# Ordering the first gate projections before the layer-B memory-attention and gating phase

A Trainium2 kernel in raw Bass, reviewed for correctness before it was run.

## The reference

~~~python
import math
import jax
import jax.numpy as jnp
from jax import lax
import numpy as np
D_MODEL = 1024
BATCH = 1
SEQ = 1024
DEPTH = 2
DEC_BATCH = 8
DEC_SEQ = 4
PAST_LEN = 512
PAGE_SIZE = 128
HEAD_DIM = 128
N_MIXERS = 2
DIL_GROUPS = ((128, 1), (512, 4), (2048, 16))
N_GROUPS = len(DIL_GROUPS)
HEADS_PER_GROUP = 4
N_HEADS_A = N_GROUPS * HEADS_PER_GROUP
WIDTH_A_QKV = N_HEADS_A * HEAD_DIM
WIDTH_A_OUT = HEADS_PER_GROUP * HEAD_DIM
N_MEM = 256
MEM_HEADS = 4
WIDTH_MEM = MEM_HEADS * HEAD_DIM
N_HEADS_B = 8
WIDTH_B = N_HEADS_B * HEAD_DIM
CONV_W = 4
CHUNK = 64
BRANCH_A = WIDTH_A_OUT + WIDTH_MEM
BRANCH_B = WIDTH_B + WIDTH_MEM
IN_A = 3 * WIDTH_A_QKV + WIDTH_MEM + BRANCH_A
IN_B = 3 * WIDTH_B + 2 * N_HEADS_B + WIDTH_MEM + BRANCH_B
N_LAYERS_A = (DEPTH + 1) // 2
N_LAYERS_B = DEPTH // 2
N_BUCKETS = 32
MAX_EXACT = N_BUCKETS // 2
MAX_DIST = 2048
EPS = 1e-6
NEG = -1e30
SCALE = HEAD_DIM ** -0.5
kernel_name = 'dilated_swa_gated_delta_hybrid_step'
def rmsnorm(x, w):
    xf = x.astype(jnp.float32)
    y = xf * lax.rsqrt(jnp.mean(xf * xf, axis=-1, keepdims=True) + EPS)
    return (y * w.astype(jnp.float32)).astype(x.dtype)
def l2norm(x):
    return x * lax.rsqrt(jnp.sum(x * x, axis=-1, keepdims=True) + EPS)
def rel_bucket(dist):
    df = jnp.maximum(dist, 1).astype(jnp.float32)
    large = MAX_EXACT + (jnp.log(df / MAX_EXACT) / math.log(MAX_DIST / MAX_EXACT)
                         * (N_BUCKETS - MAX_EXACT)).astype(jnp.int32)
    return jnp.where(dist < MAX_EXACT, dist, jnp.minimum(large, N_BUCKETS - 1))
def mem_attend(q, mk, mv):
    s = jnp.einsum('bthe,bmhe->bhtm', q, mk).astype(jnp.float32) * SCALE
    p = jax.nn.softmax(s, axis=-1).astype(mv.dtype)
    return jnp.einsum('bhtm,bmhe->bthe', p, mv)
def dilated_group_prompt(q, k, v, dil, win, bias_tab):
    B, T, H, hd = q.shape
    nb = win // dil
    span = nb * dil
    Tp = -(-T // span) * span
    nblk = Tp // span
    pad = ((0, 0), (0, Tp - T), (0, 0), (0, 0))
    qb, kb, vb = [jnp.pad(a, pad).reshape(B, nblk, nb, dil, H, hd) for a in (q, k, v)]
    def with_prev(a):
        prev = jnp.pad(a, ((0, 0), (1, 0), (0, 0), (0, 0), (0, 0), (0, 0)))[:, :-1]
        return jnp.concatenate([prev, a], axis=2)
    kk, vv = with_prev(kb), with_prev(vb)
    i = jnp.arange(nb)[:, None]
    j = jnp.arange(2 * nb)[None, :]
    dsub = i + nb - j
    band = (dsub >= 0) & (dsub <= nb)
    blk = jnp.arange(nblk)[:, None, None]
    valid = band[None] & ((blk * nb + j[None] - nb) >= 0)
    bias = bias_tab[rel_bucket(jnp.maximum(dsub, 0) * dil)].astype(jnp.float32)
    s = jnp.einsum('bnirhe,bnjrhe->bnrhij', qb, kk).astype(jnp.float32) * SCALE
    s = s + bias.transpose(2, 0, 1)
    s = jnp.where(valid[None, :, None, None], s, NEG)
    lse = jax.nn.logsumexp(s, axis=-1)
    p = jnp.exp(s - lse[..., None]).astype(v.dtype)
    o = jnp.einsum('bnrhij,bnjrhe->bnirhe', p, vv).reshape(B, Tp, H, hd)[:, :T]
    lse = lse.transpose(0, 1, 4, 2, 3).reshape(B, Tp, H)[:, :T]
    return o, lse
def dilated_group_sample(q, k, v, kbuf, vbuf, dil, win, bias_tab):
    B, T, H, hd = q.shape
    L = kbuf.shape[1]
    kc = jnp.concatenate([kbuf, k], axis=1)
    vc = jnp.concatenate([vbuf, v], axis=1)
    nk = win // dil + 1
    jd = jnp.arange(nk) * dil
    pos = PAST_LEN + jnp.arange(T)[:, None] - jd[None]
    idx = pos - (PAST_LEN - L)
    valid = (pos >= 0) & (idx >= 0)
    idx = jnp.clip(idx, 0, L + T - 1)
    kg = kc[:, idx]
    vg = vc[:, idx]
    bias = bias_tab[rel_bucket(jd)].astype(jnp.float32)
    s = jnp.einsum('bthe,btjhe->bthj', q, kg).astype(jnp.float32) * SCALE + bias.T
    s = jnp.where(valid[None, :, None, :], s, NEG)
    lse = jax.nn.logsumexp(s, axis=-1)
    p = jnp.exp(s - lse[..., None]).astype(v.dtype)
    o = jnp.einsum('bthj,btjhe->bthe', p, vg)
    keep = min(win, L + T)
    return o, lse, kc[:, L + T - keep:], vc[:, L + T - keep:]
def layer_a(h, mem_k, mem_v, w_in, w_out, rel_bias, bufs):
    B, T, _ = h.shape
    proj = h @ w_in
    q, k, v, qm, z = jnp.split(proj, [WIDTH_A_QKV, 2 * WIDTH_A_QKV, 3 * WIDTH_A_QKV,
                                      3 * WIDTH_A_QKV + WIDTH_MEM], axis=-1)
    q, k, v = [a.reshape(B, T, N_GROUPS, HEADS_PER_GROUP, HEAD_DIM) for a in (q, k, v)]
    outs, lses, new_bufs = [], [], []
    for g, (win, dil) in enumerate(DIL_GROUPS):
        bias_g = rel_bias[:, g * HEADS_PER_GROUP:(g + 1) * HEADS_PER_GROUP]
        if bufs is None:
            o, l = dilated_group_prompt(q[:, :, g], k[:, :, g], v[:, :, g], dil, win, bias_g)
            keep = min(win, T)
            nkb, nvb = k[:, T - keep:, g], v[:, T - keep:, g]
        else:
            o, l, nkb, nvb = dilated_group_sample(q[:, :, g], k[:, :, g], v[:, :, g],
                                                  bufs[2 * g], bufs[2 * g + 1], dil, win, bias_g)
        outs.append(o)
        lses.append(l)
        new_bufs.extend([nkb, nvb])
    alpha = jax.nn.softmax(jnp.stack(lses, axis=0), axis=0)
    o = jnp.einsum('gbth,gbthe->bthe', alpha.astype(h.dtype), jnp.stack(outs, axis=0))
    om = mem_attend(qm.reshape(B, T, MEM_HEADS, HEAD_DIM), mem_k, mem_v)
    branch = jnp.concatenate([o.reshape(B, T, WIDTH_A_OUT), om.reshape(B, T, WIDTH_MEM)], axis=-1)
    return (branch * jax.nn.silu(z)) @ w_out, new_bufs
def to_chunks(a, C, N):
    B, T = a.shape[:2]
    a = jnp.pad(a, [(0, 0), (0, N * C - T)] + [(0, 0)] * (a.ndim - 2))
    a = a.reshape((B, N, C) + a.shape[2:])
    return a.transpose((1, 0, 3, 2) + tuple(range(4, a.ndim)))
def gated_delta(q, k, v, g, beta, S0):
    B, T, H, dk = q.shape
    dv = v.shape[-1]
    C = min(CHUNK, T)
    N = -(-T // C)
    qc, kc, vc = to_chunks(q, C, N), to_chunks(k, C, N), to_chunks(v, C, N)
    gc = jnp.cumsum(to_chunks(g, C, N), axis=-1)
    bc = to_chunks(beta, C, N)
    tri = jnp.tril(jnp.ones((C, C), dtype=bool))
    strict = jnp.tril(jnp.ones((C, C), dtype=bool), -1)
    diff = gc[..., :, None] - gc[..., None, :]
    decay = jnp.where(tri, jnp.exp(jnp.where(tri, diff, 0.0)), 0.0)
    kb = kc * bc[..., None]
    lmat = jnp.where(strict, jnp.einsum('nbhik,nbhjk->nbhij', kb, kc) * decay, 0.0)
    rhs = jnp.concatenate([vc * bc[..., None], kb * jnp.exp(gc)[..., None]], axis=-1)
    sol = lax.linalg.triangular_solve(lmat, rhs, left_side=True, lower=True, unit_diagonal=True)
    u, w = sol[..., :dv], sol[..., dv:]
    aqk = jnp.einsum('nbhik,nbhjk->nbhij', qc, kc) * decay
    qg = qc * jnp.exp(gc)[..., None]
    g_last = gc[..., -1]
    kdec = kc * jnp.exp(g_last[..., None] - gc)[..., None]
    def step(S, xs):
        u_i, w_i, aqk_i, qg_i, kdec_i, gl_i = xs
        v_new = u_i - jnp.einsum('bhck,bhkv->bhcv', w_i, S)
        o_i = jnp.einsum('bhck,bhkv->bhcv', qg_i, S) + jnp.einsum('bhij,bhjv->bhiv', aqk_i, v_new)
        S = S * jnp.exp(gl_i)[..., None, None] + jnp.einsum('bhck,bhcv->bhkv', kdec_i, v_new)
        return S, o_i
    S, o = lax.scan(step, S0, (u, w, aqk, qg, kdec, g_last))
    o = o.transpose(1, 0, 3, 2, 4).reshape(B, N * C, H, dv)[:, :T]
    return o, S
def layer_b(h, mem_k, mem_v, w_in, conv_w, a_log, dt_bias, o_norm_w, w_out, conv_state, delta_state):
    B, T, _ = h.shape
    proj = h @ w_in
    qkv, b, a, qm, z = jnp.split(proj, [3 * WIDTH_B, 3 * WIDTH_B + N_HEADS_B,
                                        3 * WIDTH_B + 2 * N_HEADS_B,
                                        3 * WIDTH_B + 2 * N_HEADS_B + WIDTH_MEM], axis=-1)
    if conv_state is None:
        prefix = jnp.zeros((B, CONV_W - 1, 3 * WIDTH_B), qkv.dtype)
    else:
        prefix = conv_state.astype(qkv.dtype)
    xpad = jnp.concatenate([prefix, qkv], axis=1)
    conv = xpad[:, 0:T] * conv_w[0]
    for wi in range(1, CONV_W):
        conv = conv + xpad[:, wi:wi + T] * conv_w[wi]
    new_conv = xpad[:, T:]
    conv = jax.nn.silu(conv).astype(jnp.float32)
    q, k, v = [c.reshape(B, T, N_HEADS_B, HEAD_DIM) for c in jnp.split(conv, 3, axis=-1)]
    q = l2norm(q) * SCALE
    k = l2norm(k)
    beta = jax.nn.sigmoid(b.astype(jnp.float32))
    g = -jnp.exp(a_log.astype(jnp.float32)) * jax.nn.softplus(a.astype(jnp.float32)
                                                              + dt_bias.astype(jnp.float32))
    if delta_state is None:
        S0 = jnp.zeros((B, N_HEADS_B, HEAD_DIM, HEAD_DIM), jnp.float32)
        sdt = h.dtype
    else:
        S0 = delta_state.astype(jnp.float32)
        sdt = delta_state.dtype
    o, S = gated_delta(q, k, v, g, beta, S0)
    o = rmsnorm(o, o_norm_w).astype(h.dtype).reshape(B, T, WIDTH_B)
    om = mem_attend(qm.reshape(B, T, MEM_HEADS, HEAD_DIM), mem_k, mem_v).reshape(B, T, WIDTH_MEM)
    branch = jnp.concatenate([o, om], axis=-1) * jax.nn.silu(z)
    return branch @ w_out, new_conv, S.astype(sdt)
def setup_inputs(seed: int = 0) -> dict:
    key = jax.random.key(seed)
    ks = iter(jax.random.split(key, 32))
    def nrm(shape, scale):
        return jax.random.normal(next(ks), shape, jnp.float32) * scale
    def win(g):
        return (N_LAYERS_A, DEC_BATCH, min(DIL_GROUPS[g][0], PAST_LEN), HEADS_PER_GROUP, HEAD_DIM)
    mem_shape = (DEPTH, DEC_BATCH, N_MEM, MEM_HEADS, HEAD_DIM)
    dt = jnp.exp(jax.random.uniform(next(ks), (N_LAYERS_B, N_HEADS_B), jnp.float32,
                                    math.log(1e-3), math.log(1e-1)))
    return {
        'x_prompt': nrm((BATCH, SEQ, D_MODEL), 1.0),
        'x_sample': nrm((DEC_BATCH, DEC_SEQ, D_MODEL), 1.0),
        'cache_win_k0': nrm(win(0), 1.0),
        'cache_win_v0': nrm(win(0), 1.0),
        'cache_win_k1': nrm(win(1), 1.0),
        'cache_win_v1': nrm(win(1), 1.0),
        'cache_win_k2': nrm(win(2), 1.0),
        'cache_win_v2': nrm(win(2), 1.0),
        'state_conv': nrm((N_LAYERS_B, DEC_BATCH, CONV_W - 1, 3 * WIDTH_B), 1.0),
        'state_delta': nrm((N_LAYERS_B, DEC_BATCH, N_HEADS_B, HEAD_DIM, HEAD_DIM), 0.1),
        'cache_mem_k': nrm(mem_shape, 1.0),
        'cache_mem_v': nrm(mem_shape, 1.0),
        'mem_prompt': nrm((BATCH, N_MEM, D_MODEL), 1.0),
        'norm_w': 1.0 + nrm((DEPTH, D_MODEL), 0.02),
        'final_norm_w': 1.0 + nrm((D_MODEL,), 0.02),
        'rel_bias': nrm((N_BUCKETS, N_HEADS_A), 0.5),
        'w_in_a': nrm((N_LAYERS_A, D_MODEL, IN_A), D_MODEL ** -0.5),
        'w_out_a': nrm((N_LAYERS_A, BRANCH_A, D_MODEL), BRANCH_A ** -0.5),
        'w_in_b': nrm((N_LAYERS_B, D_MODEL, IN_B), D_MODEL ** -0.5),
        'conv_w': nrm((N_LAYERS_B, CONV_W, 3 * WIDTH_B), CONV_W ** -0.5),
        'a_log': jnp.log(jax.random.uniform(next(ks), (N_LAYERS_B, N_HEADS_B), jnp.float32, 1.0, 16.0)),
        'dt_bias': jnp.log(jnp.expm1(dt)),
        'o_norm_w': 1.0 + nrm((N_LAYERS_B, HEAD_DIM), 0.02),
        'w_out_b': nrm((N_LAYERS_B, BRANCH_B, D_MODEL), BRANCH_B ** -0.5),
        'w_mem_kv': nrm((DEPTH, D_MODEL, 2 * WIDTH_MEM), D_MODEL ** -0.5),
    }
def reference(x_prompt, x_sample, cache_win_k0, cache_win_v0, cache_win_k1, cache_win_v1,
              cache_win_k2, cache_win_v2, state_conv, state_delta, cache_mem_k, cache_mem_v,
              mem_prompt, norm_w, final_norm_w, rel_bias, w_in_a, w_out_a, w_in_b, conv_w,
              a_log, dt_bias, o_norm_w, w_out_b, w_mem_kv):
    xp, xs = x_prompt, x_sample
    Bp = x_prompt.shape[0]
    p_win = [[] for _ in range(2 * N_GROUPS)]
    s_win = [[] for _ in range(2 * N_GROUPS)]
    p_conv, p_delta, s_conv, s_delta, p_mk, p_mv = [], [], [], [], [], []
    for i in range(DEPTH):
        li = i // N_MIXERS
        hp = rmsnorm(xp, norm_w[i])
        hs = rmsnorm(xs, norm_w[i])
        mkv = jnp.einsum('bmd,de->bme', mem_prompt, w_mem_kv[i])
        mk_p = mkv[..., :WIDTH_MEM].reshape(Bp, N_MEM, MEM_HEADS, HEAD_DIM)
        mv_p = mkv[..., WIDTH_MEM:].reshape(Bp, N_MEM, MEM_HEADS, HEAD_DIM)
        p_mk.append(mk_p)
        p_mv.append(mv_p)
        if i % N_MIXERS == 0:
            yp, bp = layer_a(hp, mk_p, mv_p, w_in_a[li], w_out_a[li], rel_bias, None)
            ys, bs = layer_a(hs, cache_mem_k[i], cache_mem_v[i], w_in_a[li], w_out_a[li], rel_bias,
                             (cache_win_k0[li], cache_win_v0[li], cache_win_k1[li],
                              cache_win_v1[li], cache_win_k2[li], cache_win_v2[li]))
            for n in range(2 * N_GROUPS):
                p_win[n].append(bp[n])
                s_win[n].append(bs[n])
        else:
            yp, cp, dp = layer_b(hp, mk_p, mv_p, w_in_b[li], conv_w[li], a_log[li], dt_bias[li],
                                 o_norm_w[li], w_out_b[li], None, None)
            ys, cs, ds = layer_b(hs, cache_mem_k[i], cache_mem_v[i], w_in_b[li], conv_w[li],
                                 a_log[li], dt_bias[li], o_norm_w[li], w_out_b[li],
                                 state_conv[li], state_delta[li])
            p_conv.append(cp)
            p_delta.append(dp)
            s_conv.append(cs)
            s_delta.append(ds)
        xp = xp + yp
        xs = xs + ys
    y_prompt = rmsnorm(xp, final_norm_w)
    y_sample = rmsnorm(xs, final_norm_w)
    return (y_prompt, y_sample,
            jnp.stack(p_win[0]), jnp.stack(p_win[1]), jnp.stack(p_win[2]),
            jnp.stack(p_win[3]), jnp.stack(p_win[4]), jnp.stack(p_win[5]),
            jnp.stack(p_conv), jnp.stack(p_delta), jnp.stack(p_mk), jnp.stack(p_mv),
            jnp.stack(s_win[0]), jnp.stack(s_win[1]), jnp.stack(s_win[2]),
            jnp.stack(s_win[3]), jnp.stack(s_win[4]), jnp.stack(s_win[5]),
            jnp.stack(s_conv), jnp.stack(s_delta))
_drawn_inputs = setup_inputs
def setup_inputs(seed=0):
    import zlib
    import numpy as np
    out = dict(_drawn_inputs(seed))
    spreads = {}
    factors = {}
    for name, (base, spread) in spreads.items():
        noise = np.random.default_rng([zlib.crc32(name.encode()), seed]).standard_normal(out[name].shape)
        drawn = base * np.exp(spread * noise) if base else spread * noise
        out[name] = jnp.asarray(drawn.astype(out[name].dtype))
    for name, factor in factors.items():
        out[name] = (out[name] * factor).astype(out[name].dtype)
    return out
~~~

## The kernel before

This version failed with a data race:

~~~text
RaceCondition: Single-core race (core 0)
READ(arena) without proper synchronization with prior op WRITE(arena) which is Activation instruction #999, but this READ is only synchronized with Activation instructions through #998.
Prior Instruction I-16800 : ACT Activation wait:S[b_piece_done]>=53 out=[dt.float32@arena_set+36066:[[52900, 128], [1, 352]]] in=[dt.float32@bank1_set:[[512, 128], [1, 352]], 0, 1, 0] func=ActivationFunctionType.Silu  update:S[b_piece_read]++1
Current Instruction I-20835 :  PL TensorTensor out=[dt.float32@arena_set+11296:[[52900, 128], [1, 1024]]] in=[dt.float32@arena_set+11296:[[52900, 128], [1, 1024]], dt.float32@arena_set+35714:[[52900, 128], [1, 1024]]] op=AluOpType.mult  update:S[m_gated]++1
~~~

Parts that the change does not touch are left out, as marked.

~~~python
import math
from contextlib import ExitStack
import numpy as np
import concourse.bass as bass
from concourse import mybir
from concourse.alu_op_type import AluOpType as ALU
F32 = mybir.dt.float32
ACT = mybir.ActivationFunctionType
AX = mybir.AxisListType.X
P = 128
D = 1024
KD = D // P
SEQ = 1024
NT = SEQ // P
NB, DT = 8, 4
NS = NB * DT
TOK = SEQ + NS
E = 128
H = 4
GROUPS = ((128, 1), (512, 4), (2048, 16))
PAST = 512
QKV_A = 3 * H * E
HB = 8
WB = HB * E
NMEM = 256
CW = 4
NBUCKET = 32
EPS = 1e-6
NEG = -1e30
SCALE = E ** -0.5
OW = E + 2
PART = TOK // 3
TAIL = SEQ - 2 * PART
RING = 4
LEVELS = 7
# ... lines 36 to 84 left out
NMATS = M_HSEL + 1
# ... lines 86 to 88 left out
class Chain:
    def __init__(self, nc, eng, name):
        self.eng, self.sem, self.n = eng, nc.alloc_semaphore(name), 0
# ... lines 92 to 95 left out
class Ring:
    def __init__(self, nc, tile, block_of):
        self.slots, self.block_of, self.begun = tile, block_of, 0
        self.loaded = [nc.alloc_semaphore(f"weights_loaded{i}") for i in range(RING)]
        self.used = nc.alloc_semaphore("weights_used")
# ... lines 101 to 108 left out
def build(nc, ins, outs):
# ... lines 110 to 114 left out
    dram = lambda name, shape: nc.dram_tensor(name, shape, F32, kind="Internal").ap()
# ... lines 116 to 121 left out
    sb = nc.alloc_sbuf_tensor("arena", [P, size], F32)
# ... lines 123 to 139 left out
    NMB = 8
    B0 = NMB
    NSTAGE = 4 * H
    BM = B0 + 3 * NSTAGE
# ... lines 144 to 156 left out
    M_BLOCKS = [(0, 0), (0, 1), (0, 2), (0, 3), (1, 0), (1, 1), (1, 2), (2, 0), (2, 1), (1, 3), (3, 0), (3, 1),
                (2, 2), (2, 3), (3, 2), (3, 3)]
    M_AT = {x: n for n, x in enumerate(M_BLOCKS)}
# ... lines 160 to 183 left out
    bank = [nc.alloc_psum_tensor(f"bank{i}", [P, 512], F32) for i in range(8)]
    copies = nc.alloc_semaphore("copies")
    stored = {n: nc.alloc_semaphore(f"stored_{n}") for n in (
        "mem", "kv", "new_rows", "x1", "state", "conv", "sample_states0", "sample_states1", "y0", "y1")}
    gate_in = nc.alloc_semaphore("gate_inputs")
    w_out_in = [nc.alloc_semaphore(f"w_out_in{l}") for l in range(2)]
    w_out_late = nc.alloc_semaphore("w_out_late")
    phase_sems = []
    def sem(name):
        phase_sems.append(nc.alloc_semaphore(name))
# ... lines 194 to 215 left out
    WO_EARLY = (0, 1, 2, 7)
    const_in, tab_in, mats_in = (nc.alloc_semaphore(n) for n in ("const_in", "tab_in", "mats_in"))
    NTAB = 3 + H
# ... lines 219 to 222 left out
    NCOPY = 6 * NB // 2
# ... lines 224 to 227 left out
    XT = NT + 1
    TILES = [XT, XT + 1] + list(range(XT))
# ... lines 230 to 244 left out
    FRONT = [("tile", XT), ("tile", XT + 1), ("block", 0), ("block", 1), ("tile", 0), ("tile", 1), ("block", 2),
# ... lines 246 to 252 left out
    tab_row, tab_out = nc.alloc_semaphore("table_row"), nc.alloc_semaphore("table_out")
    tab_copied, b2_set = nc.alloc_semaphore("table_copied"), nc.alloc_semaphore("b2_set")
# ... lines 255 to 441 left out
    PIECES = [(0, 0), (0, 1), (1, 0), (1, 1), (2, 0), (2, 1), (0, 2), (1, 2), (2, 2)]
    EARLY, NEARLY = 5, 3
    A_TILES = list(range(NT - 1)) + [NT, NT - 1]
# ... lines 445 to 447 left out
    NC, NPRE = 11, 16
    BEGIN = 20
    SETS = ((win_sources(ck0, ck1, ck2), win_sources(cv0, cv1, cv2), 3), (mem_sources(cmk, 0), mem_sources(cmv, 0), 2))
    tiles = [[(b, c) for g in range(nset) for b in range(NB) for c in range(len(kc_)) if kc_[c][1] == g]
             for kc_, _, nset in SETS]
    NTL = [len(t) for t in tiles]
# ... lines 454 to 473 left out
    ldp = [nc.alloc_semaphore(f"cache_ready{n}") for n in range(NPRE)]
# ... lines 475 to 502 left out
    Z = [[Z_small[0], Z_wide, Z_small[1]], [Z_mem[:, 0:NB, :], Z_mem[:, NB:2 * NB, :]]]
# ... lines 504 to 510 left out
    ENT = (14, 14, 16, 12)
    EBASE = (0, 14, 28, 44, 56)
# ... lines 513 to 528 left out
    PARTS = [(j, k) for j in range(1, 9) for k in range(KD)]
    TURNS = (6, 6, 8, 0)
    FIRST = [max(n - 2, 0) for n in TURNS]
# ... lines 532 to 911 left out
    SMAX, SNORM = {("key", 1, 1): 0, ("val", 0, 1): 1}, {("key", 1, 5): 0, ("val", 0, 5): 1}
    SEXP = {("key", 1, 3): 0, ("val", 0, 3): 1}
# ... lines 914 to 943 left out
    WORDER = list(WO_EARLY) + [k for k in range(8) if k not in WO_EARLY]
# ... lines 945 to 951 left out
    NUNIT = 16 * NT
    LAST_SPLIT = 1 + max(nth[loads[n][:2]] for n in home_of if home_of[n][0] >= 7 and loads[n][2])
    LAST = BEGIN + NUNIT
# ... lines 955 to 961 left out
    SQ_AT, NM_AT, TURN_AT, EV_AT = 1, 2, 6, 8
    early_done = sem("wa_first_projections")
    S_ROW, LAST_ROW = NT - 1, NT
    U0 = 16 * (NT - 1)
    U_SUMS, U_TURN, U_OUT, U_PARTS, U_COPIES, U_FOLD = (U0 + n for n in (1, 2, 4, 5, 7, 9))
    U_ADD, U_SQ, U_NORM, U_HALF, U_XT, U_EV = (U0 + n for n in (10, 11, 12, 13, 14, 15))
# ... lines 968 to 1362 left out
    AT, MT = (take(NT, P) for _ in range(2))
    LT = take(4, P)
# ... lines 1365 to 1368 left out
    X = [None] + [sb_row.rearrange("p (c e) -> p c e", e=32) for sb_row in
# ... lines 1370 to 1377 left out
    S = take(2, P)
    cst = take(24, NB * (CW - 1))
    cwT = take(CW, 24)
    NG = 66
# ... lines 1382 to 1384 left out
    MQ, ZM = (rbase + 16100, rbase + TOK), (rbase + 16100 + TOK, rbase + 3 * TOK)
# ... lines 1386 to 1388 left out
    ZO = ((rbase, rbase + 2 * TOK), (rbase + 6 * TOK, rbase + 7 * TOK))
# ... lines 1390 to 1403 left out
    GR = ((0, 4), (4, 8))
    NPB = 9
    NWB = 5
    NG_ = 2 * HB
    RSLOT = {0: (0, "a"), 1: (0, "b"), 2: (0, "c"), 4: (1, "a"), 5: (1, "b"), 6: (1, "c"),
             8: (2, "a"), 9: (2, "b"), 10: (2, "c"), 12: (3, "a"), 13: (3, "b"), 14: (3, "c")}
    SLOTS = range(16)
    PREP = {0: ("rl", "ra"), 1: ("kt", "vt"), 2: ("kk", "qk"), 3: ("m",)}
    AT_SS, AT_ROOTS, AT_INV, AT_LOGS, AT_FACTORS, AT_OT = 3, 4, 5, 6, 7, 9
# ... lines 1413 to 1439 left out
    for n, (g, name) in enumerate(work):
# ... lines 1441 to 1443 left out
        read_at.append((who, count[who]))
    (pd, pr_, wk, rd_act, rd_dve, cvd, sild, sqd, hdv, hda, exd, mt0, onm, sqo, fac, tails, sqrt_o, cstep, xzero,
     cvs, spread) = (
        sem(f"b_{n}") for n in (
# ... lines 1448 to 1462 left out
    RQ, RK, LK, NC_, KD_, BI, RW, SO = range(8)
# ... lines 1464 to 1473 left out
    PER_HEAD = NPB * KD
    IN_B = 12
    units = [(h, j, k) for h in range(HB) for j in range(NPB) for k in range(KD)]
    units += [(HB, j, k) for j in range(IN_B) for k in range(KD)]
    AHEAD = 24
    NORM_AT = 64
# ... lines 1480 to 1516 left out
    def _(pe):
        def unit(h, j, k):
            i, part_ = PIECES[j] if h < HB else (j // 3, j % 3)
            b = 3 * h + i
            if k == 0:
                if part_ == 0:
                    ring.wait(pe, B1 + b)
                if h or j >= 2 * NEARLY:
                    pe.wait_ge(pr_, NPB * h + j - 2)
            m = nc.tensor.matmul(bank[j % 3][:, 0:PART], ring.slots[:, (B1 + b) % RING, k, :], part_in(k, part_),
                                 start=k == 0, stop=k == KD - 1)
# ... lines 1528 to 1537 left out
        def gate_parts():
            pe.wait_ge(pr_, NEARLY)
            for p0, (lo, hi) in enumerate(gate_cols_of):
                for k in range(KD):
# ... lines 1542 to 1690 left out
    def _(act):
        def gate_piece(j):
# ... lines 1693 to 1704 left out
            if part_ == 2:
                dst_s = zs[:, i - 2, :] if i > 1 else zs[:, HB, :] if i else qms[:, 0:NS]
                m = nc.scalar.activation(dst_s, bank[j % 3][:, TAIL:PART], f)
            m.then_inc(pr_, 1)
        def piece(h, j):
            if h == HB:
# ... lines 1711 to 1715 left out
            if part_ < 2:
# ... lines 1717 to 1719 left out
                nc.scalar.copy(xpad[:, i, 3 + part_ * PART:3 + (part_ + 1) * PART],
                               bank[EARLY + j if early else j % 3][:, 0:PART]).then_inc(pr_, 1)
            else:
                act.wait_ge(ring.used, B1 + 3 * h + i + 1)
                nc.scalar.copy(xpad[:, i, 3 + 2 * PART:3 + SEQ], bank[j % 3][:, 0:TAIL])
                nc.scalar.copy(xpad_s[:, i, :].rearrange("p (b w) -> p b w", w=7)[:, :, 3:7],
                               bank[j % 3][:, TAIL:PART].rearrange("p (b t) -> p b t", t=DT)).then_inc(pr_, 1)
        def silu(g, i):
            h, gr = g // 2, g % 2
# ... lines 1729 to 1788 left out
        silu(0, 1)
        for j in range(4, NPB):
            piece(0, j)
        act.wait_ge(ge, 3)
# ... lines 1793 to 1825 left out
    def _(dve):
        own = Chain(nc, dve, "b_dve")
        stepped = [0]
        def conv(g, i, w):
# ... lines 1830 to 1832 left out
            else:
                dve.wait_ge(pr_, NPB * h + (2 * i + 2 if gr == 0 else 7 + i))
            cw = cwT[:, w, i * HB + h:i * HB + h + 1]
            src = xpad[:, i, gr * 512 + w:gr * 512 + w + 512]
# ... lines 1837 to 2041 left out
    def _(pool):
# ... lines 2043 to 2046 left out
        def samples(h, i):
            b = i * HB + h
            xs = xpad_s[:, i, :].rearrange("p (b w) -> p b w", w=7)
            ds = sd[:, i, h * NS:(h + 1) * NS].rearrange("p (b t) -> p b t", t=DT)
            pool.wait_ge(pr_, NPB * h + 7 + i)
            nc.gpsimd.tensor_copy(nconv[:, b, 0:3], xpad[:, i, SEQ:SEQ + 3])
            nc.gpsimd.tensor_copy(nconv[:, b, 3:27].rearrange("p (b w) -> p b w", w=3), xs[:, :, 4:7])
# ... lines 2054 to 2077 left out
                                    hd[:, g // 2 % 2, SO, cs].unsqueeze(2).to_broadcast([P, 4, P]),
                                    ALU.mult).then_inc(onm, 1)
        def spread_diagonals(G):
            readout(pool, G, f"zz{LEVELS - 3}")
            for src, dst, n in ((Md, M_half, 2), (MTd, MT[:, slice(*GR[G % 2]), :], 4)):
                x = nc.gpsimd.tensor_tensor(
                    dst.rearrange("p c (i e) -> p c i e", e=32), src.unsqueeze(2).to_broadcast([P, 4, n, 32]),
                    mats[:, M_HSEL, 0:n].unsqueeze(1).unsqueeze(3).to_broadcast([P, 4, n, 32]), ALU.mult)
            x.then_inc(spread, 1)
        nc.gpsimd.memset(xpad[:, :, 0:CW - 1], 0.0).then_inc(xzero, 1)
        pool.wait_ge(cvi, 1)
        for i in range(3):
            prefix(0, i)
        pool.wait_ge(gev, 2)
        for k in range(1, LEVELS - 2):
            nc.gpsimd.memset(X[k], 0.0).then_inc(xzero, 1)
        squares(0)
        for i in range(3):
            samples(0, i)
        squares(1)
        for G in range(NG_ + 1):
            more = G % 2 and G + 2 < NG_
            if more:
                samples((G + 1) // 2, 0)
                samples((G + 1) // 2, 1)
            if G > 1:
                scale_outputs(G - 2)
            if more:
                samples((G + 1) // 2, 2)
            if G + 2 < NG_:
                squares(G + 2)
            if G < NG_:
                spread_diagonals(G)
        scale_outputs(NG_ - 1)
    at[0] = rbase
    take(8, TOK)
    sS2, pr2, pT2 = take(2, 256), take(2, 256), take(2, 256)
    conv_rows = take(24, P)[0:27]
    st2 = take(24)
    assert at[0] <= rbase + 13200
    offset = lambda n: rbase + n
    WO_B = [offset(13200), offset(13200 + D), offset(4 * TOK), offset(5 * TOK), mkT_at, mkT_at + 2048,
            offset(9984), offset(9984 + D), offset(9984 + 2 * D), MQ[0], ZM[0], mkT_at + 1024]
    wo_b = lambda k: sb[:, WO_B[k]:WO_B[k] + D]
    (p2, pr2d, sc2, scr2, mx2, ex2, nm2, tn2, tr2, pv2, or2, zo2, nct, ncr) = (sem(f"m_{n}") for n in (
        "piece_done", "piece_read", "scores", "scores_read", "max", "exp", "normed", "turned", "turned_read",
        "values", "values_read", "gated", "conv_turned", "conv_read"))
    nco = stored["conv"]
    NP2 = 3 * len(M_BLOCKS)
    FIRST_M, LAST_M = IN_B + 3, 2
    beside = lambda x: range(FIRST_M + x * (NP2 - FIRST_M - LAST_M) // (8 * H),
                             FIRST_M + (x + 1) * (NP2 - FIRST_M - LAST_M) // (8 * H))
    queries_read = lambda s: 3 * (M_AT[(s, 1)] + 1) - IN_B
    @block.sync
    def _(sp):
        def w_load(ks):
            for k in ks:
                sp.dma_start(wo_b(k), w_out_b[0][k * P:(k + 1) * P]).then_inc(w_out_in[1], 16)
        readout(sp, NG_ - 1, "ot")
        w_load(range(6))
        sp.wait_ge(ncr, 6)
        sp.dma_start(p_conv[0, 0].rearrange("w (b p) -> w b p", p=P), conv_rows[0:3]).then_inc(nco, 16)
        sp.dma_start(s_conv[0].rearrange("b w (k p) -> (b w) k p", p=P), conv_rows[3:27]).then_inc(nco, 16)
        ring.load(sp, B2 + 11)
        sp.wait_ge(nco, 32)
        w_load(range(6, 9))
        ring.load(sp, B2 + 15)
        sp.wait_ge(or2, 8 * (H - 1))
        w_load(range(9, 11))
        ring.load(sp, B2 + 16)
    @block.tensor
    def _(pe):
        def piece(j):
            b, part_ = j // 3, j % 3
            if part_ == 0:
                ring.wait(pe, B2 + b)
            pe.wait_ge(pr_ if j < IN_B + 3 else pr2d, j - 2 + NPB * HB if j < IN_B + 3 else j - 2 - IN_B)
            for k in range(KD):
                m = nc.tensor.matmul(bank[part_][:, 0:PART], ring.slots[:, (B2 + b) % RING, k, :],
                                     part_in(k, part_), start=k == 0, stop=k == KD - 1)
            m.then_inc(p2 if part_ < 2 else ring.used, 1)
        def turn_probs(x):
            pe.wait_ge(nm2, x + 1)
            after(pe, tr2, x - 1)
            for c in range(2):
                m = nc.tensor.transpose(bank[5 + x % 2][:, c * P:(c + 1) * P], pr2[:, x % 2, c * P:(c + 1) * P], ident)
            m.then_inc(tn2, 1)
        def values(x):
            s = x // 8
            pe.wait_ge(tr2, x + 1)
            after(pe, or2, x)
            for c in range(2):
                m = nc.tensor.matmul(bank[7][:, 0:P], mv[:, 2 + c, s * E:(s + 1) * E], pT2[:, x % 2, c * P:(c + 1) * P],
                                     start=c == 0, stop=c == 1)
            m.then_inc(pv2, 1)
        def scores(x):
            s, u = x // 8, x % 8
            if not u:
                after(pe, pr2d, queries_read(s))
            after(pe, scr2, x - 1)
            nc.tensor.matmul(bank[3 + x % 2][:, 0:256], mq_of(s)[:, u * P:(u + 1) * P], mkT[:, H + s, :],
                             start=True, stop=True).then_inc(sc2, 1)
        for t in range(6):
            if t == 4:
                scores(0)
            if t % 2 == 0:
                piece(IN_B + t // 2)
            if not t:
                readout(pe, NG_ - 1, "ot")
            after(pe, ncr, t - 1)
            for b in range(4):
                m = nc.tensor.transpose(bank[5 + t % 2][0:27, b * P:(b + 1) * P], nconv[:, 4 * t + b, :], ident)
            m.then_inc(nct, 1)
        pe.wait_ge(ncr, 6)
        for x in range(8 * H):
            if x:
                scores(x)
                turn_probs(x - 1)
            for j in beside(x):
                piece(j)
            if x:
                values(x - 1)
        piece(NP2 - 2)
        turn_probs(8 * H - 1)
        piece(NP2 - 1)
        values(8 * H - 1)
    @block.scalar
    def _(act):
        def piece(j):
            b, part_ = j // 3, j % 3
            s, i = M_BLOCKS[b]
            if part_ < 2:
                act.wait_ge(p2, 2 * (b - IN_B // 3) + part_ + 1)
            else:
                act.wait_ge(ring.used, B2 + b + 1)
            n = PART if part_ < 2 else TAIL
            cs = slice(part_ * PART, part_ * PART + n)
            if i == 0:
                if part_ == 0:
                    after(act, or2, 8 * (s - 1))
                dst, dst_s = mq_of(s)[:, cs], qms[:, s * NS:(s + 1) * NS]
            elif i == 1:
                dst, dst_s = zm_of(s)[:, cs], zs[:, HB + s, :]
            else:
                if part_ == 0:
                    after(act, zo2, 2 * (s - 2) + i - 1)
                dst, dst_s = zo_of(s, i - 2)[:, cs], zs[:, 2 * s + i - 2, :]
            f = ACT.Silu if i else ACT.Copy
            m = nc.scalar.activation(dst, bank[part_][:, 0:n], f)
            if part_ == 2:
                m = nc.scalar.activation(dst_s, bank[2][:, TAIL:PART], f)
            m.then_inc(pr2d, 1)
        for j in range(IN_B, FIRST_M - 1):
            piece(j)
        for s in range(H):
            for u in range(8):
                x = 8 * s + u
                act.wait_ge(mx2, x + 1)
                after(act, pv2, x - 1)
                nc.scalar.activation(pr2[:, x % 2, :], sS2[:, x % 2, :], ACT.Exp, bias=st2[:, u:u + 1],
                                     accum_out=st2[:, 8 + u:9 + u]).then_inc(ex2, 1)
                if not x:
                    piece(FIRST_M - 1)
                for j in beside(x):
                    piece(j)
        for j in range(NP2 - LAST_M, NP2):
            piece(j)
    @block.vector
    def _(dve):
        own = Chain(nc, dve, "m_dve")
        def conv_turned(t):
            dve.wait_ge(nct, t + 1)
            nc.vector.tensor_copy(conv_rows[:, 4 * t:4 * t + 4, :].rearrange("p a b -> p (a b)"),
                                  bank[5 + t % 2][0:27, :]).then_inc(ncr, 1)
        def normed(s, u):
            x = 8 * s + u
            dve.wait_ge(ex2, x + 1)
            own(nc.vector.reciprocal(st2[:, 16 + u:17 + u], st2[:, 8 + u:9 + u]))
            nc.vector.tensor_scalar(pr2[:, x % 2, :], pr2[:, x % 2, :], st2[:, 16 + u:17 + u], None,
                                    ALU.mult).then_inc(nm2, 1)
        def turned(s, u):
            x = 8 * s + u
            dve.wait_ge(tn2, x + 1)
            nc.vector.tensor_copy(pT2[:, x % 2, :], bank[5 + x % 2][:, 0:256]).then_inc(tr2, 1)
        def outputs(s, u):
            x = 8 * s + u
            dve.wait_ge(pv2, x + 1)
            nc.vector.tensor_tensor(brT[:, HB + s, u * P:(u + 1) * P], bank[7][:, 0:P],
                                    zm_of(s)[:, u * P:(u + 1) * P], ALU.mult).then_inc(or2, 1)
        def top(x):
            if x % 8 == 0:
                after(dve, pr2d, queries_read(x // 8))
            dve.wait_ge(sc2, x + 1)
            after(dve, ex2, x - 1)
            nc.vector.tensor_scalar(sS2[:, x % 2, :], bank[3 + x % 2][:, 0:256], SCALE, None,
                                    ALU.mult).then_inc(scr2, 1)
            dve.wait_ge(scr2, x + 1)
            nc.vector.reduce_max(st2[:, x % 8:x % 8 + 1], sS2[:, x % 2, :], axis=AX, negate=True).then_inc(mx2, 1)
        for t in range(4):
            conv_turned(t)
        top(0)
        normed(0, 0)
        for t in range(4, 6):
            conv_turned(t)
        for x in range(1, 8 * H):
            top(x)
            turned((x - 1) // 8, (x - 1) % 8)
            normed(x // 8, x % 8)
            outputs((x - 1) // 8, (x - 1) % 8)
        turned(H - 1, 7)
        outputs(H - 1, 7)
    @block.gpsimd
    def _(pool):
        copy_cache(pool, ck0, sk0, 128, DT)
        copy_cache(pool, cv0, sv0, 128, DT)
        readout(pool, NG_ - 1, "ot")
        for s in range(H):
            for i in range(2):
                after(pool, pr2d, 3 * (M_AT[(s, 2 + i)] + 1) - IN_B)
                v = brT[:, 2 * s + i, 0:SEQ]
                nc.gpsimd.tensor_tensor(v, v, zo_of(s, i)[:, 0:SEQ], ALU.mult).then_inc(zo2, 1)
    def x1_of(n):
        return x1[n * P:min((n + 1) * P, TOK)]
    NB2, NC = 12, 7
    ORDER_B = (0, 1, 2, 3, 4, 5, 6, 8, 9, 10, 7, 11)
    at[0] = rbase + TOK
    snew = take(2, 4, P)
    assert at[0] <= rbase + 2 * TOK
    at[0] = rbase + 3 * TOK
    vex = take(2, 4, P)
    at[0] = rbase + 6 * TOK
    Zd_words = [sb[:, o:o + NB * P] for o in (rbase, rbase + 2 * TOK)] + [take(NB * P), take(NB * P)]
    stq = take(3, 4, P)
    assert at[0] <= WO_B[6]
    at[0] = mkT_at + 3 * 1024
    sq = take(2, 256)
    kdec_s, vb_s = take(2, P), take(2, P)
    assert at[0] <= qs_at
    at[0] = ZM[0] + TOK
    MTs = take(2, P)
    sw, sm_ = take(2, 10), take(4)
    at[0] = hT_at
    xs, wb, junk = take(2, D), take(D), take(D)
    Zm = [take(NB, P), take(NB, P)]
    LTs, ATs, Ms, Xs, rs, vns, os_, t1s, KSr = (take(2, P) for _ in range(9))
    assert at[0] <= hT_at + KD * TOK
    kc = ring_words[:, 0:NC * 512].rearrange("p (n c) -> p n c", c=512)
    osum = ring_words[:, NC * 512:NC * 512 + P]
    S_m = ring_words[:, NC * 512 + P:NC * 512 + 3 * P].rearrange("p (n c) -> p n c", c=P)
    kT = sb[:, qs_at:qs_at + 1024].rearrange("p (n c) -> p n c", c=512)
    Zd = [[Zd_words[2 * i + t].rearrange("p (n c) -> p n c", c=P) for t in range(2)] for i in range(2)]
    NQ = 2 * NB
    NK = 2 * NB
    steps = [("ss", 0), ("kv", 0), ("kk", 0)] + [("key", i) for i in range(3)] + [("rows", 0)]
    steps += [("key", i) for i in range(3, 8)] + [("m", 0)] + [("key", i) for i in range(8, 11)] + [("x", 0)]
    steps += [("key", i) for i in range(11, 14)] + [("z", 0)] + [("key", i) for i in range(14, 16)]
    steps += [("ks", j) for j in range(NQ)] + [("probs", 0), ("tr", 0)] + [("val", i) for i in range(3)] + [("av", 0)]
    for j in range(NQ):
        steps += [("val", j + 3)] if j + 3 < NK else []
        steps += [("up", j)]
    steps += [("sum", 0), ("dout", 0)]
    turns = {}
    for s in steps:
        if s[0] in ("ss", "key", "probs", "sum"):
            turns[s] = len(turns)
    SMAX, SEXP, SNORM = ("ks", 1), ("ks", 4), ("ks", 7)
    tile_of = list(range(NT - 1)) + [NT, NT - 1]
    rows = lambda o: NS if tile_of[o] == NT else P
    per_tile = 2 * NB2
    NUNIT = per_tile * NT
    SAMPLE_AT = per_tile * (NT - 1)
    BY0, BK0, BS = 0, 2, 4
    B5, B6, B7 = 5, 6, 7
    ldc = [sem(f"wb_cache_loaded{i}") for i in range(NC)]
    krd = [sem(f"wb_turn_read{i}") for i in range(2)]
    ldx = [sem(f"wb_x_loaded{i}") for i in range(2)]
    ld3 = [sem(f"wb_states_in{i}") for i in range(3)]
    (zz, zd, qz, qd, ktd, std, ssr, smx, sexp, sn, ptv, vd, oc, ob) = (
        sem(f"wb_{n}") for n in ("zeroed", "deltas_zeroed", "queries_spread", "deltas_spread", "turned", "scores", "scores_read", "max",
                                 "exp", "softmax", "probs_spread", "values", "sums_copied", "sample_out"))
    (w_in, yd, ya, sq_x, root, nm, spd, spr) = (sem(f"wb_{n}") for n in (
        "norm_w_in", "y_done", "y_added", "squared", "root", "normed", "sample_parts", "sample_parts_read"))
    (dsq, dpe, ddv, dac, du, dks, dsu, dsv, dvx) = (sem(f"d_{n}") for n in (
        "squares", "pe", "dve", "act", "unit", "state_products", "update", "updated", "expanded"))
    dso = (stored["sample_states0"], stored["sample_states1"])
    yo = (stored["y0"], stored["y1"])
    w_ready = w_out_in[1]
    def spread(v):
        return bass.AP(v.tensor, v.offset, [v.ap[0]] + [[P + DT, NB], [NS, H], [1, DT]])
    def gathered(x):
        return x.rearrange("p (h b t) -> p b h t", h=H, t=DT)
    def units_at(t):
        return range(2 * t, 2 * t + 2) if t >= 2 else ()
    FIRST_UNITS = 4
    LAST = NUNIT // 2
    rows2 = lambda b, o: b[:, o:o + 256].rearrange("p (t i) -> p t i", t=2)
    tl = lambda v, t: v[:, t * P:(t + 1) * P]
    @block.sync
    def _(sp):
        def key_load(n):
            kv, i = n // NK, n % NK
            b, c = i % NB, i // NB
            if n >= NC:
                m = n - NC
                if m < NK:
                    sp.wait_ge(ktd, turns[("key", m)] + 1)
                else:
                    sp.wait_ge(vd, m - NK + 1)
            sp.dma_start(kc[:, n % NC, :], mem_sources((cmk, cmv)[kv], 1)[c][0](b)).then_inc(ldc[n % NC], 16)
        def state_load(n):
            q = n % NQ
            t, b = q // NB, q % NB
            if n >= 3:
                m = n - 3
                sp.wait_ge(dks if m < NQ else dsv, m + 1 if m < NQ else m - NQ + 1)
            sp.dma_start(stq[:, n % 3], state_delta[0, b, 4 * t:4 * t + 4].rearrange("h k v -> k h v")
                         ).then_inc(ld3[n % 3], 16)
        def state_store(m):
            t, b = m // NB, m % NB
            sp.wait_ge(dsv, m + 1)
            sp.dma_start(s_delta[0, b, 4 * t:4 * t + 4].rearrange("h k v -> k h v"), snew[:, m % 2]
                         ).then_inc(dso[m % 2], 16)
        sp.wait_ge(ring.used, B2 + len(M_BLOCKS))
        for n in range(NC):
            key_load(n)
        sp.wait_ge(pv2, 8 * H)
        sp.dma_start(wo_b(NB2 - 1), w_out_b[0][(NB2 - 1) * P:NB2 * P]).then_inc(w_out_late, 16)
        sp.wait_ge(or2, 8 * H)
        sp.wait_ge(zo2, 2 * H)
        for n in range(3):
            state_load(n)
        nk, ns = NC, 3
        for s in steps:
            if s[0] in ("key", "val") and nk < 2 * NK:
                key_load(nk)
                nk += 1
            if s[0] in ("ks", "up") and ns < 2 * NQ:
                state_load(ns)
                ns += 1
            if s[0] == "up" and s[1]:
                state_store(s[1] - 1)
        state_store(NQ - 1)
        for d in dso:
            sp.wait_ge(d, 16 * NQ // 2)
        sp.wait_ge(copies, 16 * NCOPY)
    @block.gpsimd
    def _(pool):
        def x_load(o):
            if o >= 2:
                pool.wait_ge(yo[o % 2], 16 * (o // 2))
            pool.dma_start(xs[0:rows(o), o % 2], x1_of(tile_of[o])).then_inc(ldx[o % 2], 16)
        def store(o):
            pool.wait_ge(nm, o + 1)
            n = tile_of[o]
            dst = y_prompt[0, n * P:(n + 1) * P] if n < NT else y_sample.rearrange("b t d -> (b t) d")
            pool.dma_start(dst, xs[0:rows(o), o % 2]).then_inc(yo[o % 2], 16)
        pool.wait_ge(ring.used, B2 + len(M_BLOCKS))
        pool.wait_ge(pr2d, NP2 - IN_B)
        pool.dma_start(wb, final_w.unsqueeze(0).to_broadcast([P, D])).then_inc(w_in, 16)
        x_load(0)
        x_load(1)
        for v in Zm:
            nc.gpsimd.memset(v, 0.0).then_inc(zz, 1)
        pool.wait_ge(zz, 2)
        for g in range(2):
            nc.gpsimd.tensor_copy(spread(Zm[g]), gathered(qms)).then_inc(qz, 1)
        pool.wait_ge(zd, 4)
        for i in range(2):
            for t in range(2):
                nc.gpsimd.tensor_copy(spread(Zd[i][t]), gathered(tl(sd[:, 1 - i, :], t))).then_inc(qd, 1)
        for o in range(NT + 1):
            store(o)
            if o + 2 <= NT:
                x_load(o + 2)
        pool.wait_ge(yo[0], 16 * ((NT + 2) // 2))
        pool.wait_ge(yo[1], 16 * ((NT + 1) // 2))
    @block.tensor
    def _(pe):
        def turn_bank(name):
            w = turns[name]
            after(pe, krd[w % 2], w // 2)
            return bank[BK0 + w % 2]
        def scores(i):
            w = turns[("key", i)]
            g = i // NB
            pe.wait_ge(krd[w % 2], w // 2 + 1)
            if i % NB == 0:
                pe.wait_ge(qz, g + 1)
            for h in range(H):
                x = nc.tensor.matmul(bank[BS][h * NS:(h + 1) * NS, g * P:(g + 1) * P],
                                     Zm[g][:, i % NB, h * NS:(h + 1) * NS], kT[:, w % 2, h * P:(h + 1) * P],
                                     start=i % NB == 0, stop=i % NB == NB - 1)
            x.then_inc(std, 1)
        def key(i):
            pe.wait_ge(ldc[i % NC], 16 * (i // NC + 1))
            o = turn_bank(("key", i))
            for h in range(H):
                x = nc.tensor.transpose(o[:, h * P:(h + 1) * P], kc[:, i % NC, h * P:(h + 1) * P], ident)
            x.then_inc(ktd, 1)
        def value(i):
            j = NK + i
            pe.wait_ge(ldc[j % NC], 16 * (j // NC + 1))
            if not i:
                pe.wait_ge(ptv, 2)
            for h in range(H):
                x = nc.tensor.matmul(bank[BS][h * NS:(h + 1) * NS, 0:P], Zm[i // NB][:, i % NB, h * NS:(h + 1) * NS],
                                     kc[:, j % NC, h * P:(h + 1) * P], start=i == 0, stop=i == NK - 1)
            x.then_inc(vd, 1)
        def state_products(j):
            t, b = j // NB, j % NB
            pe.wait_ge(ld3[j % 3], 16 * (j // 3 + 1))
            if not j:
                pe.wait_ge(qd, 4)
                pe.wait_ge(du, 2)
            for i in range(2):
                for hh in range(H):
                    m = nc.tensor.matmul(bank[B7 - i][hh * NS:(hh + 1) * NS, t * P:(t + 1) * P],
# ... lines 2495 to 2562 left out
        def unit(u):
            o, half, j = u // per_tile, u // NB2 % 2, u % NB2
            k = ORDER_B[j]
            if not u:
                pe.wait_ge(w_ready, 16 * (NB2 - 1))
                pe.wait_ge(zo2, 2 * H - 1)
                pe.wait_ge(or2, 8 * (H - 1))
                pe.wait_ge(pr2d, NP2 - IN_B - 2)
            if u == NB2 - 2:
                pe.wait_ge(zo2, 2 * H)
# ... lines 2573 to 2627 left out
        pe.wait_ge(or2, 8 * H)
        pe.wait_ge(pr2d, NP2 - IN_B)
        kind_at = lambda t: steps[t][0] if t < len(steps) else None
        t = 0
# ... lines 2632 to 2853 left out
INS = ['x_prompt', 'x_sample', 'cache_win_k0', 'cache_win_v0', 'cache_win_k1', 'cache_win_v1', 'cache_win_k2',
# ... lines 2855 to 2863 left out
def kernel(**inputs):
# ... lines 2865 to 2869 left out
    ins = [nc.dram_tensor(n, a.shape, mybir.dt.from_np(a.dtype), kind="ExternalInput").ap()
           for n, a in arrays.items()]
    shapes = out_shapes()
    outs = [nc.dram_tensor(f"out_{i}", s, F32, kind="ExternalOutput").ap() for i, s in enumerate(shapes)]
# ... lines 2874 to 2877 left out
~~~

## The change

The first twelve gate and query pieces of layer B are projected at the end of the delta-rule phase, and ScalarE counts them on `pr_`. The next phase uses them: GpSimd multiplies the gates into `brT`, and VectorE multiplies the memory-attention outputs by `zm_of(0)`. The change makes both engines wait until all 72 head pieces and 12 gate pieces have been read out (`NPB * HB + IN_B`) before they start on this data. That closes the reported race and leaves the interleaving of attention with the remaining projections as it was.

~~~diff
--- before.py
+++ after.py
@@ -2274,8 +2274,9 @@
             dve.wait_ge(scr2, x + 1)
             nc.vector.reduce_max(st2[:, x % 8:x % 8 + 1], sS2[:, x % 2, :], axis=AX, negate=True).then_inc(mx2, 1)
         for t in range(4):
             conv_turned(t)
+        dve.wait_ge(pr_, NPB * HB + IN_B)
         top(0)
         normed(0, 0)
         for t in range(4, 6):
             conv_turned(t)
@@ -2290,8 +2291,9 @@
     def _(pool):
         copy_cache(pool, ck0, sk0, 128, DT)
         copy_cache(pool, cv0, sv0, 128, DT)
         readout(pool, NG_ - 1, "ot")
+        pool.wait_ge(pr_, NPB * HB + IN_B)
         for s in range(H):
             for i in range(2):
                 after(pool, pr2d, 3 * (M_AT[(s, 2 + i)] + 1) - IN_B)
                 v = brT[:, 2 * s + i, 0:SEQ]
~~~

## The check

The check is the build for the chip, then a run in the instruction-level simulator with its race detector on. The run must end, and the outputs must be finite and agree with the reference within bounds. The ways it can end:

A. it passes
B. a data race: two accesses to the same memory (SBUF, PSUM or DRAM) that nothing orders, a PSUM bank conflict among them
C. a semaphore race: a wait that different increments can meet, or an increment or clear that is not ordered with a wait and can change what the wait sees
D. deadlock or hang: instructions wait on each other for ever, whether the build finds the cycle, the simulator stops, or the run times out
E. NaN or inf turns up in an output or on the way
F. wrong values: finite, but they differ from the reference by more than the check allows
G. a read of memory that was never written or still holds another tile's data, or an access out of bounds
H. the build refuses the kernel: no space, an operand or instruction that the hardware rules do not allow, or a check of the builder such as low-precision accumulation
I. the chip stops the program with an error

## The review, before the run

**The reported race.** The operand at 35714 with its part-1 write at +352 fits `zo_of(0, 1)`, written by gate pieces 9 to 11. For that block the old guard `after(pool, pr2d, 3 * (M_AT[(s, 2 + i)] + 1) - IN_B)` is 3·4−12 = 0, so it waited for nothing. The new `pool.wait_ge(pr_, NPB * HB + IN_B)` waits for 72+12 = 84. The last gate piece is the 84th increment, so the race is closed.

**Can `pr_` reach 84?** TensorE already needs it: piece 14 waits for 14−2+72 = 84. The gate pieces need nothing that VectorE or GpSimd does after the new waits. VectorE has done `conv_turned(0..3)` by then, which covers TensorE's t = 5 wait for `ncr` ≥ 4. The new waits cause no hang themselves.

**Gate buffers for later s.** `pr2d` targets match ScalarE's order 12..47; for (1,2) the target is 9, pieces 12 to 20. `zo2` targets 1 to 4 match the reuse of `ZO`. `queries_read(s)` covers both `mq_of(s)` and `zm_of(s)`. Safe.

**Small rings.** `sS2`, `pr2` and `pT2` have two slots, guarded by `ex2`, `pv2` and VectorE's own order. Banks 3 to 7 are guarded by `scr2`, `tr2`, `ncr` and `or2`. Safe.

**Weight loads.** `conv_rows` is overwritten only after `nco` reaches 32. `MQ[0]` and `ZM[0]` are overwritten only after `or2` reaches 24. Safe.

**Cross-engine order in the interleaved loop (least trusted).** `FIRST_M` = 15, `NP2` = 48 and `LAST_M` = 2, so `beside(x)` runs from 15 + 31x//32 to 15 + 31(x+1)//32. It is empty for x = 0 and holds exactly piece x+14 afterwards. So `beside(7)` = range(15+6, 15+7) = [21].

Piece 21 is block 7, `M_BLOCKS[7]` = (2, 0), part 0. In ScalarE's `piece` this takes `after(act, or2, 8 * (s - 1))`, which waits for `or2` ≥ 8. Only `outputs` increments `or2`, so ScalarE needs `outputs(0, 7)`.

VectorE's loop is `top(x)`, `turned(x-1)`, `normed(x)`, `outputs(x-1)`. `outputs(0, 7)` therefore belongs to x = 8 and stands after `normed(1, 0)`. That call waits with `dve.wait_ge(ex2, x + 1)`, so `ex2` ≥ 9, which is the exponential of x = 8. ScalarE issues that exponential only after `for j in beside(x): piece(j)` of x = 7, that is, after piece 21.

The cycle is:
- ScalarE, piece 21, holds at `or2` ≥ 8 with `or2` = 7.
- VectorE, `normed(1, 0)`, holds at `ex2` ≥ 9 with `ex2` = 8.
- TensorE finishes x = 8: piece 22 needs `pr2d` ≥ 8, and pieces 12 to 20 give 9; `values(7)` needs `tr2` ≥ 8 and `or2` ≥ 7. At x = 9 it stops in `turn_probs(8)` on `nm2` ≥ 9.

Nothing else can release it. The Trainium skill's tensor-engine page says ScalarE and VectorE queues are strict FIFO, so neither engine can pass its wait. `or2` has 32 increments in all, the number the last phase waits for, so no hidden increment helps.

The next such place is harmless. Piece 30, block (3, 0), needs `or2` ≥ 16 and sits in `beside(16)`, after the exponential of x = 16 that `outputs(15)` depends on. Only s = 2 comes one trip too early. Putting `outputs` before `normed`, or delaying piece 21 by one trip, would break the cycle.

The earlier version stopped at the second GpSimd multiply, near the start of this phase. Its report says nothing about trip 7. The Trainium skill's page on debugging hangs names an unsatisfiable set of semaphore waits as a cause; this is one.

**Numerics and operands.** The change adds only waits; shapes, dtypes and values are untouched.

Chances: A 6%, B 7%, C 1%, D 82%, E 0.5%, F 1.5%, G 1%, H 0.5%, I 0.5%.

Forecast: D.

## The result

The version deadlocked.

~~~text
DeadlockException: Deadlock detected!
simulate(): machine quiescent with 14 timeline(s) still parked — deadlock:
  core 0 I-19508: parked on SemWait { wait: SyncWait { sync_type: semaphore, id: 104, ant_name: Some("weights_used"), wait_mode: sem_ge_imm, wait_value: Some(96), wait_reg: None }, receive_overhead_ns: 0 }
  core 0 I-19736: parked on SemWait { wait: SyncWait { sync_type: semaphore, id: 181, ant_name: Some("m_normed"), wait_mode: sem_ge_imm, wait_value: Some(9), wait_reg: None }, receive_overhead_ns: 12 }
  core 0 I-20253: parked on SemWait { wait: SyncWait { sync_type: semaphore, id: 185, ant_name: Some("m_values_read"), wait_mode: sem_ge_imm, wait_value: Some(8), wait_reg: None }, receive_overhead_ns: 8 }
  core 0 I-20255: parked on DeviceAcquire { device: Engine { engine: Activation, component: WAIT_STAGE }, role: OTHER, parts: DeviceParts { mask: 65535, mode: 0 } }
  core 0 I-20514: parked on SemWait { wait: SyncWait { sync_type: semaphore, id: 180, ant_name: Some("m_exp"), wait_mode: sem_ge_imm, wait_value: Some(9), wait_reg: None }, receive_overhead_ns: 7 }
  core 0 I-20516: parked on DeviceAcquire { device: Engine { engine: DVE, component: WAIT_STAGE }, role: OTHER, parts: DeviceParts { mask: 65535, mode: 0 } }
  core 0 I-20518: parked on DeviceAcquire { device: Engine { engine: DVE, component: WAIT_STAGE }, role: OTHER, parts: DeviceParts { mask: 65535, mode: 0 } }
  core 0 I-20520: parked on DeviceAcquire { device: Engine { engine: DVE, component: WAIT_STAGE }, role: OTHER, parts: DeviceParts { mask: 65535, mode: 0 } }
  core 0 I-20841: parked on SemWait { wait: SyncWait { sync_type: semaphore, id: 176, ant_name: Some("m_piece_read"), wait_mode: sem_ge_imm, wait_value: Some(18), wait_reg: None }, receive_overhead_ns: 35 }
  core 0 I-20843: parked on DeviceAcquire { device: Engine { engine: Pool, component: WAIT_STAGE }, role: OTHER, parts: DeviceParts { mask: 65535, mode: 0 } }
  core 0 I-20845: parked on DeviceAcquire { device: Engine { engine: Pool, component: WAIT_STAGE }, role: OTHER, parts: DeviceParts { mask: 65535, mode: 0 } }
  core 0 I-20847: parked on DeviceAcquire { device: Engine { engine: Pool, component: WAIT_STAGE }, role: OTHER, parts: DeviceParts { mask: 65535, mode: 0 } }
  core 0 I-20849: parked on DeviceAcquire { device: Engine { engine: Pool, component: WAIT_STAGE }, role: OTHER, parts: DeviceParts { mask: 65535, mode: 0 } }
  core 0 I-21011: parked on DeviceAcquire { device: Engine { engine: Pool, component: WAIT_STAGE }, role: OTHER, parts: DeviceParts { mask: 65535, mode: 0 } }
  Core 0: DVE waits for ACT, ACT waits for DVE.
[cut]
~~~

## The repair

A later version passed the same check. Against the failing version:

~~~diff
--- before.py
+++ after.py
@@ -2208,21 +2208,23 @@
             s, i = M_BLOCKS[b]
             if part_ < 2:
                 act.wait_ge(p2, 2 * (b - IN_B // 3) + part_ + 1)
             else:
                 act.wait_ge(ring.used, B2 + b + 1)
             n = PART if part_ < 2 else TAIL
             cs = slice(part_ * PART, part_ * PART + n)
             if i == 0:
                 if part_ == 0:
-                    after(act, or2, 8 * (s - 1))
+                    after(act, sc2, 8 * (s - 1))
                 dst, dst_s = mq_of(s)[:, cs], qms[:, s * NS:(s + 1) * NS]
             elif i == 1:
+                if part_ == 0:
+                    after(act, or2, 8 * (s - 1))
                 dst, dst_s = zm_of(s)[:, cs], zs[:, HB + s, :]
             else:
                 if part_ == 0:
                     after(act, zo2, 2 * (s - 2) + i - 1)
                 dst, dst_s = zo_of(s, i - 2)[:, cs], zs[:, 2 * s + i - 2, :]
             f = ACT.Silu if i else ACT.Copy
             m = nc.scalar.activation(dst, bank[part_][:, 0:n], f)
             if part_ == 2:
                 m = nc.scalar.activation(dst_s, bank[2][:, TAIL:PART], f)
~~~

## Why

**The fault.** ScalarE and VectorE wait for each other inside the interleaved attention loop. `beside(7)` is `range(15 + 31*7//32, 15 + 31*8//32)` = `range(21, 22)`, so ScalarE runs piece 21 in trip x = 7. Piece 21 is block 7, `M_BLOCKS[7]` = (2, 0), part 0, and takes `after(act, or2, 8 * (s - 1))` with s = 2. That is the parked wait on `m_values_read` for 8.

**Code order on ScalarE.** Trip 7 issues the exponential of x = 7, then piece 21. The exponential of x = 8 comes after it, in the next trip. So at piece 21 `ex2` stands at 8.

**Code order on VectorE.** Trip x = 8 runs `top(8)`, `turned(0, 7)`, `normed(1, 0)`, then `outputs(0, 7)`. The eighth increment of `or2` is made by `outputs(0, 7)`. Before it stands `dve.wait_ge(ex2, x + 1)` in `normed(1, 0)`, which asks for 9. That is the parked wait on `m_exp`.

ScalarE therefore needs `outputs(0, 7)`, which lies behind VectorE's wait, and VectorE needs the exponential of x = 8, which lies behind ScalarE's wait. The tool's last line says this: "Core 0: DVE waits for ACT, ACT waits for DVE."

The other waits that can be counted follow from the cycle:
- TensorE reaches trip 9 and stops in `turn_probs(8)` at `nm2` ≥ 9.
- ScalarE has finished pieces 12 to 20, so `pr2d` is 9.
- GpSimd's third multiply, with target 9, can pass. Its fourth, for block (1, 3) at index 9, asks for 3·10 − 12 = 18.

**The added waits.** VectorE and GpSimd are both parked beyond `wait_ge(pr_, NPB * HB + IN_B)`, so those lines take no part. No race was reported in this run. The lines of the cycle stand unchanged in the earlier version, which stopped at its race first. Whether it would have hung here is not run.

**The repair.** The guard on the query block was stronger than the buffer needs. `mq_of(s)` is read, in the code printed, only by the matmul in `scores`, which raises `sc2`. The new `after(act, sc2, 8 * (s - 1))` asks for `sc2` ≥ 8. TensorE issues `scores(7)` in trip 7 ahead of its own piece 21, whose result ScalarE awaits anyway, so no exponential of x = 8 is needed. This line breaks the cycle. It still orders the overwrite after the reads, so it cures the fault.

The old wait also covered `zm_of(s)`, written later by block (s, 1) and read by `outputs`. The repair puts `after(act, or2, 8 * (s - 1))` there. Block (2, 1) starts at piece 24, in `beside(10)`, after the exponential of x = 10. By then `ex2` has passed 9, VectorE can reach `outputs(0, 7)`, and `or2` reaches 8. For s = 3 the wait sits at piece 33, trip 19, which is later than needed in the same way.

**Not settled.** The exponential of x = 10 already awaits `top(10)`, which VectorE issues after `outputs(0, 7)`. Whether the moved `or2` wait is strictly needed, or only states that order openly, is not run. The parked wait on `weights_used` for 96 cannot be counted, because `Ring.load`, `B1` and `B2` are left out. The tool does not place it in the cycle. The bodies of `after`, `mq_of` and `zm_of` are left out too. The two entries in `MQ` and `ZM` and the factor `8 * (s - 1)` fit a two-slot rotation.

## On a chip

The chip should hang as well: the cycle lies in the program order and semaphore values of two engines and does not depend on timing. The Trainium skill's page "TensorE: Matmul & The Clock Gate" says ScalarE and VectorE queues are strict FIFO, and "Debugging Trainium Hangs" lists an unsatisfiable set of semaphore waits as a cause of hangs. No run on a chip is shown.

## The review in hindsight

The review was right in letter and mechanism. The deciding step was to evaluate `beside(7)` to [21], identify piece 21 as block (2, 0), and then place `or2` ≥ 8 before the exponential of x = 8 on ScalarE and `ex2` ≥ 9 before `outputs(0, 7)` on VectorE. It predicted the three parked values, 8 on `or2`, 9 on `ex2` and 9 on `nm2`, exactly as the tool printed them. It also went past the changed lines: it judged the reported race closed first and then kept tracing the phase that the race had hidden.

Its two remedies, moving `outputs` ahead of `normed` or delaying piece 21 by a trip, agree with the order of the code but are not run. The repair took a third way, a weaker guard. The review did not ask which engine last reads `mq_of`, and that question leads straight to `sc2`. This is no error in the forecast.

## What to carry to other kernels

When a fix removes the failure that stopped a run early, trace the code after that point too, since that run may not have reached it. In a software-pipelined loop, evaluate the schedule formula for each trip that holds a buffer-reuse wait, and check that the increment it awaits does not stand behind an instruction the waiting engine issues later. For each reused buffer, check which instructions read its old contents, on every engine, and which semaphores show those reads done: one wait borrowed for two buffers can be stronger than one of them needs, and here that closed the cycle.
